# A change to a kernel

A Trainium2 kernel in raw Bass. Each change is traced through the code before it is run; then its result is given, and at the end why.

## The inputs

From the reference program:

~~~python
D_MODEL = 1024
BATCH = 1
SEQ = 512
DEPTH = 2
DEC_BATCH = 8
DEC_SEQ = 8
PAST_LEN = 2048
PAGE_SIZE = 128
MIX = D_MODEL
N_MIXERS = 4
GROUP_W = MIX // N_MIXERS
HEAD_DIM = 64
HEADS = GROUP_W // HEAD_DIM
CHUNK = 128
ROPE_BASE = 10000.0
FORGET_BIAS = 3.0
MOE_GROUPS = 4
EXPERTS_PER_GROUP = 4
N_EXPERTS = MOE_GROUPS * EXPERTS_PER_GROUP
TOP_K_IN_GROUP = 2
D_EXPERT = D_MODEL // 4
ALPHA = (2 * DEPTH) ** 0.25
BETA = (8 * DEPTH) ** -0.25
LN_EPS = 1e-5
RMS_EPS = 1e-6
COL_NAMES = ('a_u', 'a_v', 'b_q', 'b_k', 'b_v', 'b_g', 'c_q', 'c_k', 'c_v', 'c_o', 'c_i', 'c_f', 'd_q', 'd_k', 'd_v', 'd_f')
COL_WIDTHS = (GROUP_W,) * 10 + (HEADS, HEADS) + (GROUP_W,) * 3 + (HEADS,)
D_IN = sum(COL_WIDTHS)
VALUE_COLS = ('b_v', 'c_v', 'd_v')
kernel_name = 'hymba_style_hybrid_decoder_step'
~~~

The reference program's inputs, by name, type and shape:

~~~text
x_prompt: float32 [1, 512, 1024]
x_sample: float32 [8, 8, 1024]
cache_k: float32 [2, 160, 128, 4, 64]
cache_v: float32 [2, 160, 128, 4, 64]
cache_logf: float32 [2, 160, 128, 4]
page_table: int32 [8, 16]
state_ret: float32 [2, 8, 4, 64, 64]
state_mlstm_c: float32 [2, 8, 4, 64, 64]
state_mlstm_n: float32 [2, 8, 4, 64]
state_mlstm_m: float32 [2, 8, 4]
w_in: float32 [2, 1024, 3340]
b_in: float32 [2, 3340]
w_s: float32 [2, 4, 128, 128]
b_s: float32 [2, 4, 128]
g_mix: float32 [2, 1024]
w_out: float32 [2, 1024, 1024]
ln1_g: float32 [2, 1024]
ln1_b: float32 [2, 1024]
w_rg: float32 [2, 1024, 4]
b_rg: float32 [2, 4]
w_re: float32 [2, 4, 1024, 4]
b_re: float32 [2, 4, 4]
w1: float32 [2, 16, 1024, 256]
w3: float32 [2, 16, 1024, 256]
w2: float32 [2, 16, 256, 1024]
ln2_g: float32 [2, 1024]
ln2_b: float32 [2, 1024]
~~~

## The kernel

This version passes the check below. Parts that the changes do not touch are left out, as marked.

~~~python
import numpy as np
from contextlib import ExitStack
import concourse.bass as bass
from concourse import mybir
from concourse.alu_op_type import AluOpType as ALU
F32 = mybir.dt.float32
U32 = mybir.dt.uint32
I32 = mybir.dt.int32
ACT = mybir.ActivationFunctionType
AX = mybir.AxisListType
P = 128
D_MODEL = 1024
SEQ = 512
DEPTH = 2
DEC_BATCH = 8
DEC_SEQ = 8
PAST_LEN = 2048
PAGE_SIZE = 128
N_PAGES = PAST_LEN // PAGE_SIZE
N_POOL = (5 * DEC_BATCH * N_PAGES) // 4
HEADS = 4
HD = 64
GW = HEADS * HD
PAIRS = HEADS // 2
EXPERTS = 16
GROUPS = 4
D_EXPERT = D_MODEL // 4
ALPHA = (2 * DEPTH) ** 0.25
LN_EPS = 1e-5
RMS_EPS = 1e-6
SCALE = HD ** -0.5
KD = D_MODEL // P
NT = SEQ // P + 1
NP = NT - 1
NS = DEC_BATCH * DEC_SEQ
TOK = SEQ + NS
TOP_K = 2
BLOCK = P
MORE = TOP_K * TOK // (BLOCK + 1)
MORE_PER_EXPERT = -(-TOK // BLOCK) - 1
N_BLOCKS = EXPERTS + MORE
assert MORE % 2 == 0
KPP = PAST_LEN // P
RPP = PAGE_SIZE // KPP
BP = DEC_BATCH // 2
NEG = -1e30
RESET = -3e38
# ... lines 48 to 53 left out
D_IN = _at
SLAB = 512
N_SLABS = -(-D_IN // SLAB)
MERGED = ("a_u", "b_q", "c_q", "d_q")
def make_tables():
# ... lines 59 to 67 left out
    def put(name, a):
        a = np.asarray(a, np.float64)
        a = a.reshape(a.shape[0], -1)
        full = np.zeros((P, a.shape[1]), f)
        full[:a.shape[0]] = a.astype(f)
        parts.append((name, full))
# ... lines 74 to 112 left out
    put("c_dec_s", np.tile(np.exp(log_g * DEC_SEQ), (P, 1)))
# ... lines 114 to 121 left out
    put("rank", np.tile(np.arange(GROUPS, 0, -1), (P, 1)))
    put("before", s < t)
    e = np.arange(EXPERTS)
    put("first_row", np.tile(e * BLOCK, (P, 1)))
    put("more_row", np.tile(EXPERTS * BLOCK - BLOCK - e * BLOCK, (P, 1)))
    put("count", np.tile(np.arange(MORE), (P, 1)))
    put("experts", np.tile(e, (P, 1)))
# ... lines 129 to 133 left out
TABLE_COLS, TABLES = make_tables()
class Due:
    def __init__(self):
        self.n = {}
    def __call__(self, sem, k=1):
        self.n[sem.name] = self.n.get(sem.name, 0) + k
        return self.n[sem.name]
def b3(ap, n):
    return ap.unsqueeze(2).to_broadcast([ap.shape[0], ap.shape[1], n])
def rep(ap, n):
    return ap.unsqueeze(1).to_broadcast([ap.shape[0], n, ap.shape[1]])
def decoder(nc, d):
    ctx = ExitStack()
    with ctx:
        def sb(name, shape, dt=F32):
            return ctx.enter_context(nc.sbuf_tensor(name, shape, dt))
        signals = []
        def sig(name):
            s = ctx.enter_context(nc.semaphore(name))
            signals.append(s)
            return s
        tab = sb("tab", [P, TABLES.shape[1]])
        def T(name, n=P):
            at, w = TABLE_COLS[name]
            return tab[0:n, at:at + w]
# ... lines 159 to 163 left out
        vbuf = sb("vbuf", [P, KPP * GW])
# ... lines 165 to 180 left out
        xd = nc.dram_tensor("expert_in", (N_BLOCKS * BLOCK, D_MODEL), F32, kind="Internal").ap()
        yd = nc.dram_tensor("expert_out", (N_BLOCKS * BLOCK, D_MODEL), F32, kind="Internal").ap()
        ps = ctx.enter_context(nc.psum_tensor("ps", [P, 8, SLAB], F32))
        zt = z[:, :].rearrange("p (t c) -> p t c", t=NT)
        xTv = xT[:, :].rearrange("p (k n) -> p k n", k=KD)
        def Z(t, name, n=P, w=GW):
            c = COLS[name]
            return zt[0:n, t, c:c + w]
        def Zall(name, w=GW):
            c = COLS[name]
            return zt[:, :, c:c + w]
        cut = [0]
        def stat(w):
            cut[0] += w
            assert cut[0] <= 600, cut[0]
            return small[:, cut[0] - w:cut[0]]
        def carve(tensor, start, *dims):
            n = int(np.prod(dims))
            v = tensor[:, start:start + n]
            if len(dims) == 2:
                v = v.rearrange("p (a b) -> p a b", b=dims[1])
            if len(dims) == 3:
                v = v.rearrange("p (a b c) -> p a b c", b=dims[1], c=dims[2])
            return v
# ... lines 205 to 232 left out
        NK = KPP + 1
        HQ = HEADS * DEC_SEQ
# ... lines 235 to 253 left out
        yg = carve(z, 0, NT, TOP_K, D_MODEL)
        moe_small = carve(z, 10240, 2000)
        r_at = [0]
        def rview(*dims):
            n = int(np.prod(dims))
            r_at[0] += n
            assert r_at[0] <= 2000
            return carve(moe_small, r_at[0] - n, *dims)
        r_gm, r_gw, r_v1, r_v2, r_vd, r_ex, r_w1, r_w2, r_m = [rview(NT) for _ in range(9)]
        r_goh, r_gd, r_ge, r_el, r_oh1, r_oh2, r_e2l = [rview(NT, 4) for _ in range(7)]
        r_t16 = rview(NT, GROUPS, 4)
        r_hot = [rview(NT, EXPERTS) for _ in range(TOP_K)]
        r_pick = rview(NT, EXPERTS)
        r_pos, r_row = rview(NT, EXPERTS), rview(NT, EXPERTS)
        r_tot, r_nb, r_cum, r_more = [rview(EXPERTS) for _ in range(4)]
        r_owner3 = rview(MORE, EXPERTS)
        r_plan = rview(N_BLOCKS + 1)
        r_even = rview(MORE // 2)
        r_rowf = rview(NT, TOP_K)
        w13 = [ring[:, s, :].rearrange("p (w k f) -> p w k f", w=2, k=KD) for s in range(2)]
        w2 = [ring[:, 2, s * 2048:(s + 1) * 2048].rearrange("p (f n) -> p f n", f=2) for s in range(2)]
        slab = [ring[:, s, :].rearrange("p (k n) -> p k n", k=KD) for s in range(3)]
        CACHE_STEPS = 8 * (DEC_BATCH + 1)
        MT, BC, NEW = 260, 388, 420
        CU = HEADS * (HD + 1)
        rows = [P] * NP + [NS]
        tiles = range(NT)
        s_tab = ctx.enter_context(nc.semaphore("tables_loaded"))
        s_x0 = ctx.enter_context(nc.semaphore("tokens_loaded"))
        s_zero = ctx.enter_context(nc.semaphore("tails_zeroed"))
        s_idx = ctx.enter_context(nc.semaphore("rows_numbered"))
        s_fill = ctx.enter_context(nc.semaphore("expert_in_filled"))
        with nc.Block() as block:
            @block.sync
            def _(sp):
                sp.dma_start(tab[:, :], d["tables"]).then_inc(s_tab, 16)
                for i in range(N_PAGES):
                    sp.dma_start(pages[i * RPP:(i + 1) * RPP, :],
                                 d["page_table"][:, i:i + 1].rearrange("b o -> o b").to_broadcast([RPP, DEC_BATCH]),
                                 allow_slow_non_contiguous=True).then_inc(s_tab, 16)
                sp.dma_start(x[:, 0:NP, :], d["x_prompt"].rearrange("o (t p) n -> p (o t) n", p=P)).then_inc(s_x0, 16)
                sp.dma_start(x[0:NS, NP, :], d["x_sample"].rearrange("b s n -> (b s) n")).then_inc(s_x0, 16)
                sp.wait_ge(s_zero, 1)
                sp.wait_ge(s_x0, 32)
            @block.vector
            def _(dve):
                dve.memset(zero[:, :], 0.0).then_inc(s_zero, 1)
                dve.memset(x[NS:P, NP, :], 0.0)
                dve.memset(zt[NS:P, NP, :], 0.0)
                dve.wait_ge(s_tab, 16 * (1 + N_PAGES))
                dve.tensor_scalar(idx_f[:, :], pages[:, :], float(RPP), T("sub_row"), ALU.mult, ALU.add).then_inc(s_idx, 1)
# ... lines 305 to 325 left out
        chain_v = sig("chain_v")
# ... lines 327 to 397 left out
        e_ym = sig("e_ym")
        e_tot = sig("e_tot")
        rms_s = sig("rms_s")
        rms_r = sig("rms_r")
        merged = sig("merged")
        m_ps = sig("m_ps")
        m_sb = sig("m_sb")
        wout_in = sig("wout_in")
        o_ps = sig("o_ps")
        o_var = sig("o_var")
        o_rstd = sig("o_rstd")
        ln_n = sig("ln_n")
        ln_par = sig("ln_par")
        h_ps = sig("h_ps")
        sil_sb = sig("sil_sb")
        y_ps = sig("y_ps")
        w13_in0 = sig("w13_in0")
        w13_in1 = sig("w13_in1")
        w2_in0 = sig("w2_in0")
        w2_in1 = sig("w2_in1")
        r_ps = sig("r_ps")
        r_w = sig("r_w")
        r_exp = sig("r_exp")
        r_lg = sig("r_lg")
        r_e2 = sig("r_e2")
# ... lines 423 to 426 left out
        y_init = sig("y_init")
        y_free = sig("y_free")
        r_picked = sig("r_picked")
        r_pos_ps = sig("r_pos_ps")
# ... lines 431 to 440 left out
        k_in = [ctx.enter_context(nc.semaphore(f"k_gathered{i}")) for i in range(2)]
        v_in = ctx.enter_context(nc.semaphore("v_gathered"))
        l_in = ctx.enter_context(nc.semaphore("logf_gathered"))
        x_sent = ctx.enter_context(nc.semaphore("tokens_sent"))
        y_back = [ctx.enter_context(nc.semaphore(f"outputs_back{t}")) for t in range(NT)]
# ... lines 446 to 480 left out
        def v4(ap):
            return ap.rearrange("p t (h e) -> p t h e", h=HEADS)
        def th(ap, a=NT):
            return ap.rearrange("p (t h) -> p t h", t=a)
        def over_e(ap4, n=HD):
            return ap4.unsqueeze(3).to_broadcast([*ap4.shape, n])
        def heads(ap, w=HD):
            return ap.rearrange("p (h e) -> p h e", e=w)
        def by_par(ap):
            return ap.rearrange("p (b a) e -> p a b e", a=2)
        with nc.Fori(0, DEPTH) as layer:
            L = bass.ds(layer, 1)
            with nc.Block() as block:
                @block.sync
                def _(sp):
                    sp.dma_start(vbuf[:, 0:D_IN], d["b_in"][L, :].to_broadcast([P, D_IN])).then_inc(bias_in, 16)
                    w_in_l = d["w_in"][L].rearrange("o (k p) c -> p (o k) c", p=P)
                    w_slab = (w_slab0, w_slab1, w_slab2)
                    def load_slab(g):
                        w = min(SLAB, D_IN - g * SLAB)
                        sp.dma_start(slab[g % 3][:, :, 0:w], w_in_l[:, :, g * SLAB:g * SLAB + w]).then_inc(w_slab[g % 3], 16)
                    for g in range(3):
                        load_slab(g)
                    with sp.If(layer < 1):
                        for rows_d in (xd, yd):
                            sp.dma_start(rows_d.rearrange("(p a) (c n) -> p (a c) n", p=P, n=P),
                                         zero[:, :].unsqueeze(1).to_broadcast([P, N_BLOCKS * D_MODEL // P, P])).then_inc(s_fill, 16)
                    ws_l = d["w_s"][L].rearrange("o h t s -> t (o h) s")
                    bs_l = d["b_s"][L].rearrange("o h t -> t (o h)")
# ... lines 510 to 533 left out
                    for i, name in enumerate(("ln1_g", "ln1_b", "ln2_g", "ln2_b")):
                        sp.dma_start(vbuf[:, i * D_MODEL:(i + 1) * D_MODEL],
                                     d[name][L, :].to_broadcast([P, D_MODEL])).then_inc(ln_par, 16)
                    sp.wait_ge(m_ps, 2 * NT)
                    sp.dma_start(wr[:, :, 0:GROUPS], d["w_rg"][L].rearrange("o (k p) g -> p (o k) g", p=P)).then_inc(r_w, 16)
# ... lines 539 to 545 left out
                    def load_w13(e, s):
                        sp.dma_start(w13[s][:, 0], d["w1"][e].rearrange("o (p k) f -> p (o k) f", p=P)).then_inc(w13_in[s], 16)
                        sp.dma_start(w13[s][:, 1], d["w3"][e].rearrange("o (p k) f -> p (o k) f", p=P)).then_inc(w13_in[s], 16)
                    def load_w2(e, s):
                        sp.dma_start(w2[s], d["w2"][e].rearrange("o (p f) n -> p (o f) n", p=P)).then_inc(w2_in[s], 16)
                    def expert_of(k):
                        return bass.ds(layer * EXPERTS + sp.value_load(plan[0:1, bass.ds(k, 1)], min_val=0, max_val=EXPERTS - 1), 1)
# ... lines 553 to 566 left out
                @block.gpsimd
                def _(pool):
                    ck = d["cache_k"].rearrange("l n (a b) h e -> (l n a) (b h e)", b=KPP // 2)
                    cv = d["cache_v"].rearrange("l n (a b) h e -> (l n a) (b h e)", b=KPP)
                    cl = d["cache_logf"].rearrange("l n (a b) h -> (l n a) (b h)", b=KPP)
                    def gather(to, table, b, sem):
                        pool.indirect_dma_start(to, None, table, bass.IndirectOffsetOnAxis(idx_u[:, b:b + 1], 0)).then_inc(sem, 16)
                    pool.wait_ge(idx_set, 2)
                    def gather_keys(b, half):
                        w = KPP * GW // 2
                        pool.indirect_dma_start(kbuf[:, half * w:(half + 1) * w], None, ck,
                                                bass.IndirectOffsetOnAxis(idx_k[:, half, b:b + 1], 0)).then_inc(k_in[half], 16)
                    for half in range(2):
                        gather_keys(0, half)
                    pool.wait_ge(z_sb, NT * N_SLABS)
                    gather(vbuf[:, :], cv, 0, v_in)
                    for b in range(DEC_BATCH):
                        gather(lfg[:, b, :, :].rearrange("p a b -> p (a b)"), cl, b, l_in)
                    for b in range(DEC_BATCH):
                        if b < DEC_BATCH - 1:
                            for half in range(2):
                                pool.wait_ge(e_kps, 8 * b + 4 * (half + 1))
                                gather_keys(b + 1, half)
                        if b > 0:
                            pool.wait_ge(e_pv, b)
                            gather(vbuf[:, :], cv, b, v_in)
                    pool.wait_ge(s_fill, 32)
                    pool.wait_ge(planned, 1)
                    for t in tiles:
                        n = rows[t]
                        for c in range(TOP_K):
                            pool.indirect_dma_start(xd, bass.IndirectOffsetOnAxis(rows_u[0:n, t, c:c + 1], 0), x[0:n, t, :], None).then_inc(x_sent, 16)
                    pool.wait_ge(y_stored, 1)
                    for t in tiles:
                        n = rows[t]
                        for c in range(TOP_K):
                            pool.indirect_dma_start(yg[0:n, t, c, :], None, yd, bass.IndirectOffsetOnAxis(rows_u[0:n, t, c:c + 1], 0)).then_inc(y_back[t], 16)
                @block.scalar
                def _(act):
                    due = Due()
                    own = Due()
                    def link(ins):
                        ins.then_inc(chain_a, 1)
                        act.wait_ge(chain_a, own(chain_a))
                    def f(out, in_, fn, **kw):
                        return nc.scalar.activation(out, in_, fn, **kw)
                    def rsqrt(out, in_, eps, scale, sem):
                        link(f(out, in_, ACT.Ln, scale=scale, bias=eps))
                        f(out, out, ACT.Exp, scale=-0.5).then_inc(sem, 1)
                    def store(out, in_, **kw):
                        act.dma_start(out, in_, **kw).then_inc(stored, 16)
                        own(stored, 16)
                    for i in range(2 * NT):
                        t, hf = i // 2, i % 2
                        act.wait_ge(xT_ps, i + 1)
                        f(xTv[:, 4 * hf:4 * hf + 4, t * P:t * P + rows[t]], ps[:, 4 + i % 3, 0:4 * rows[t]].rearrange("p (k n) -> p k n", k=4),
                          ACT.Copy).then_inc(xT_sb, 1)
                    act.wait_ge(z_sb, NT * 1)
                    f(zt[:, :, 0:2 * GW], zt[:, :, 0:2 * GW], ACT.Gelu_apprx_tanh).then_inc(gelu_done, 1)
# ... lines 626 to 641 left out
                    link(f(fe, fa, ACT.Exp))
                    f(fe, fe, ACT.Ln, bias=1.0).then_inc(f_exp, 1)
                    act.wait_ge(f_gates, 1)
                    store(d["logf_prompt"][L].rearrange("o a (t p) h -> p (o a t) h", p=P), th(lf)[:, 0:NP, HEADS:])
                    store(d["logf_sample"][L].rearrange("o b t h -> (o b t) h"), th(lf)[0:NS, NP, HEADS:])
                    act.wait_ge(e_T, 1)
                    f(kTn, ps[:, 0, 2 * NS:4 * NS].rearrange("p (a n) -> p a n", a=2), ACT.Copy).then_inc(e_Tsb, 1)
                    def copy_scores(r):
                        act.wait_ge(e_row, 2 * r + 2)
                        if r >= 2:
                            act.wait_ge(e_s, r - 1)
                        f(srow[r % 2][0:HQ], ps[0:HQ, 1, :], ACT.Copy).then_inc(e_rsb, 1)
                    def cache_step(u):
                        i, g = u // 8, u % 8
                        if i < DEC_BATCH:
                            act.wait_ge(e_kps, u + 1)
                            if u >= 2:
                                act.wait_ge(e_row, u - 1)
                            f(kTs[u % 2], ps[:, 0, :], ACT.Copy).then_inc(e_ksb, 1)
                            if g in (2, 4, 6):
                                copy_scores(4 * i + g // 2 - 1)
                        if g == 6 and i > 0:
                            act.wait_ge(e_xs, i)
                            if i > 2:
                                act.wait_ge(e_pv, i - 2)
                            f(pp[(i - 1) % 2], xs[(i - 1) % 2], ACT.Exp).then_inc(e_p, 1)
                        if g == 7 and i < DEC_BATCH:
                            copy_scores(4 * i + 3)
                    steps = iter(range(CACHE_STEPS))
                    def cache_steps(n):
                        for _ in range(n):
                            cache_step(next(steps))
                    for t in tiles:
                        n = rows[t]
                        act.wait_ge(b_T, t + 1)
                        src = ps[:, 4, 0:4 * n].rearrange("p (a n) -> p a n", a=4)
                        f(qkT[:, 0:2, 0:n], src[:, 0:2], ACT.Copy).then_inc(b_Tsb, 1)
                        f(qkT[:, 2:4, 0:n], src[:, 2:4], ACT.Copy, scale=SCALE).then_inc(b_Tsb, 1)
                        cache_steps(3 if t < NP else 3 + HEADS)
                        if t == NP - 1:
# ... lines 682 to 689 left out
                    for t in tiles:
                        n = rows[t]
                        act.wait_ge(c_T, t + 1)
                        src = ps[:, 4, 0:4 * n].rearrange("p (a n) -> p a n", a=4)
                        f(qkT[:, 0:2, 0:n], src[:, 0:2], ACT.Copy).then_inc(c_Tsb, 1)
                        f(qkT[:, 2:4, 0:n], src[:, 2:4], ACT.Copy, scale=SCALE).then_inc(c_Tsb, 1)
                        if t > 0:
                            act.wait_ge(c_up, t)
                        else:
                            act.wait_ge(c_free, 1)
                        f(vx[0:n, :, 0:HD], heads(Z(t, "c_v", n)), ACT.Copy).then_inc(c_vx, 1)
                        cache_steps(1)
                        act.wait_ge(c_t, t + 1)
                        for h in range(HEADS):
                            c = t * HEADS + h
                            f(wexp[0:n, h, 0:n], wexp[0:n, h, 0:n], ACT.Exp, bias=gi[0:n, c:c + 1]).then_inc(c_w, 1)
                        cache_steps(2)
                        act.wait_ge(c_mt, t + 1)
                        f(we[0:n], wx[0:n], ACT.Exp).then_inc(c_exps, 1)
                        act.wait_ge(c_gin, t + 1)
                        f(ge[0:n], gx[0:n], ACT.Exp).then_inc(c_gs, 1)
                        cache_steps(3 if t < NP else 2 + HEADS)
                        if t == NP - 1:
# ... lines 713 to 728 left out
                    for t in range(NP):
                        act.wait_ge(d_T, t + 1)
                        src = ps[:, 4 + 2 * (t % 2), :].rearrange("p (a n) -> p a n", a=4)
                        f(qTa[:, :, t * P:(t + 1) * P], src[:, 0:2], ACT.Copy, scale=SCALE).then_inc(d_Tsb, 1)
                        f(kTa[:, :, t * P:(t + 1) * P], src[:, 2:4], ACT.Copy).then_inc(d_Tsb, 1)
                        if t % 2:
                            cache_steps(1)
                    cache_steps(1)
                    act.wait_ge(rs_out, 16 * DEC_BATCH)
                    for m in range(NP * HEADS + 1):
# ... lines 739 to 743 left out
                        if m > 0:
                            w = (m - 1) // HEADS + 1
                            act.wait_ge(d_pT, m)
                            f(pT[(m - 1) % 2][:, 0:w, :], ps[:, 5, 0:w * P].rearrange("p (a n) -> p a n", n=P),
                              ACT.Copy).then_inc(d_pTsb, 1)
                        if m < NP * HEADS:
                            cache_steps(1)
# ... lines 751 to 753 left out
                    for at in (slice(0, 3 * NT * HEADS), slice(3 * NT * HEADS, 4 * NT * HEADS)):
                        act.wait_ge(rms_s, due(rms_s))
                        rsqrt(n_sum[:, at], n_sum[:, at], T("rms_eps"), 1.0 / HD, rms_r)
                    def layer_norm(t):
                        n = rows[t]
                        act.wait_ge(o_var, due(o_var))
                        rsqrt(lnr[0:n, 0:1], lnmv[0:n, 1:2], T("ln_eps", n), 1.0, o_rstd)
                    for i in range(2 * NT):
# ... lines 762 to 765 left out
                        f(xTv[:, 4 * hf:4 * hf + 4, t * P:t * P + rows[t]], ps[:, 4 + i % 3, 0:4 * rows[t]].rearrange("p (k n) -> p k n", k=4),
                          ACT.Copy).then_inc(xT_sb, 1)
                    act.wait_ge(r_lg, 1)
                    f(r_ge, r_gd, ACT.Exp).then_inc(r_exp, 1)
                    act.wait_ge(r_e2, 1)
                    f(r_ex, r_vd, ACT.Exp).then_inc(r_e2x, 1)
                    act.wait_ge(planned, 1)
                    last_pair = act.value_load(plan[0:1, N_BLOCKS:N_BLOCKS + 1], min_val=EXPERTS // 2 - 1, max_val=N_BLOCKS // 2 - 1)
                    act.wait_ge(x_sent, layer * (16 * NT * TOP_K) + 16 * NT * TOP_K)
                    xg_in, y_out = (xg_in0, xg_in1), (y_out0, y_out1)
                    def load_block(k, s):
                        act.dma_start(xg[s], xd[bass.ds(k * BLOCK, BLOCK), :]).then_inc(xg_in[s], 16)
                    def turn_block(k2, s):
                        for hf in range(2):
                            act.wait_ge(xgT_ps, k2 + (hf + 1))
                            f(xgT[s][:, 4 * hf:4 * hf + 4, :], ps[:, hf, :].rearrange("p (k n) -> p k n", k=4), ACT.Copy).then_inc(xgT_sb, 1)
                    def act_block(i, k, s, more, turn):
                        if more:
                            load_block(k + 2, s)
                        act.wait_ge(h_ps, k + 1)
                        f(sil[s], ps[:, 2 + s, 0:2 * BLOCK], ACT.Silu).then_inc(sil_sb, 1)
                        if turn:
                            turn_block(k * 2 + 2, 1 - s)
                        act.wait_ge(y_ps, k + 1)
                        act.wait_ge(y_out[s], i * 16 + 16)
                        f(yo[s][:, SLAB:], ps[:, 5 + 2 * s, :], ACT.Copy).then_inc(y_sb, 1)
                        act.wait_ge(y_sb, k * 2 + 5)
                        act.dma_start(yd[bass.ds(k * BLOCK, BLOCK), :], yo[s]).then_inc(y_out[s], 16)
# ... lines 794 to 798 left out
                    with act.Fori(0, last_pair) as i:
                        act_block(i, i * 2, 0, True, True)
                        act_block(i, i * 2 + 1, 1, True, True)
                    lp = last_pair
                    act_block(lp, lp * 2, 0, False, True)
                    act_block(lp, lp * 2 + 1, 1, False, False)
                    for s in range(2):
                        act.wait_ge(y_out[s], last_pair * 16 + 32)
                    act.sem_inc(y_stored, 1)
                    for t in tiles:
                        f(x[0:rows[t], t, :], x[0:rows[t], t, :], ACT.Copy, scale=ALPHA).then_inc(y_init, 1)
                    for t in tiles:
                        layer_norm(t)
                    act.wait_ge(stored, own(stored, 0))
                @block.vector
                def _(dve):
                    due = Due()
                    own = Due()
                    V = nc.vector
                    def link(ins, sem=None):
                        sem = sem or chain_v
                        ins.then_inc(sem, 1)
                        dve.wait_ge(sem, own(sem))
                    def tt(out, a, b, op):
                        return V.tensor_tensor(out, a, b, op)
# ... lines 824 to 891 left out
                    def sample_queries(name):
                        link(V.tensor_copy(qd2[0:NS].rearrange("p h (r e) -> p h r e", r=2),
                                           heads(Z(NP, name, NS)).unsqueeze(2).to_broadcast([NS, HEADS, 2, HD])), qm_q)
                        dve.wait_ge(qm_ps, due(qm_ps))
                        for bp in range(BP):
                            m = tt(qm[:, bp], ps[:, 4, 0:GW].rearrange("p (h n) -> p h n", h=HEADS),
                                   rep(T("seq_of")[:, bp * NS:(bp + 1) * NS], HEADS), ALU.mult)
                        m.then_inc(qm_sb, 1)
                    def sample_keys(w):
                        for h in range(HEADS):
                            if h > 0:
                                dve.wait_ge(km_used, due(km_used))
                            tt(km[0:NS], rep(kd[0:NS, h * HD:(h + 1) * HD], DEC_BATCH), b3(T("in_seq", NS), HD), ALU.mult).then_inc(km_sb, 1)
                            cache_steps(1)
                        due(km_used)
                        dve.wait_ge(km_used, own(km_used, HEADS))
# ... lines 908 to 923 left out
                    link(m)
                    dve.wait_ge(l_in, layer * (16 * DEC_BATCH) + 16 * DEC_BATCH)
                    link(V.tensor_reduce(sufp.rearrange("p (b h) -> p b h", h=HEADS), lfg.rearrange("p b k h -> p b h k"), AX.X, ALU.add), e_tot)
                    dve.wait_ge(e_cumps, 1)
# ... lines 928 to 930 left out
                    def finish_sequence(i):
                        dve.wait_ge(e_pv, i + 1)
                        link(V.reciprocal(prec[0:HQ, 0:1], ps[0:HQ, 3, GW:GW + 1]))
                        V.scalar_tensor_tensor(ym[0:HQ, i], ps[0:HQ, 3, 0:GW], prec[0:HQ, 0:1], T("own_head", HQ), ALU.mult, ALU.mult).then_inc(e_ym, 1)
                    def cache_step(u):
# ... lines 936 to 938 left out
                        X = xs[i % 2]
                        if g == 0:
# ... lines 941 to 944 left out
                            S = ps[:, 2, :].rearrange("p (k h t) -> p (k h) t", h=HEADS, t=DEC_SEQ)
# ... lines 946 to 963 left out
                    def cache_steps(n):
                        for _ in range(n):
                            cache_step(next(steps))
# ... lines 967 to 1082 left out
                    def d_finish(c):
                        dve.wait_ge(d_o, HEADS * (c + 1))
                        dve.wait_ge(d_exp, HEADS * (c + 1))
                        at = slice(c * HEADS, (c + 1) * HEADS)
                        link(V.reciprocal(drec[:, at], rsum[:, at]))
                        tt(heads(Z(c, "d_q")), heads(ps[:, 7, 0:GW]), b3(drec[:, at], HD), ALU.mult).then_inc(d_y, 1)
# ... lines 1089 to 1114 left out
                    def head_norm(a):
                        y = v4(Zall(MERGED[a]))
                        link(tt(y, y, over_e(th(n_sum[:, a * NT * HEADS:(a + 1) * NT * HEADS])), ALU.mult))
# ... lines 1118 to 1131 left out
                    for i in range(2 * NT):
# ... lines 1133 to 1135 left out
                        tt(xTv[:, 4 * hf:4 * hf + 4, t * P:t * P + n], ps[:, 4 + i % 4, 0:4 * n].rearrange("p (k n) -> p k n", k=4),
                           b3(gmix[:, 4 * hf:4 * hf + 4], n), ALU.mult).then_inc(m_sb, 1)
                    def layer_norm(t, gcol_, src):
                        n = rows[t]
                        X = src[0:n, t, :]
                        for hf in range(2):
                            m = V.bn_stats(lnst[0:n, 6 * hf:6 * hf + 6], X[:, hf * 512:hf * 512 + 512])
                        link(m)
                        link(V.bn_aggr(lnmv[0:n, :], lnst[0:n, :]), o_var)
                        dve.wait_ge(o_rstd, due(o_rstd))
                        link(V.tensor_scalar(X, X, lnmv[0:n, 0:1], lnr[0:n, 0:1], ALU.subtract, ALU.mult))
                        g = gcol_ * D_MODEL
                        link(tt(X, X, vbuf[0:n, g:g + D_MODEL], ALU.mult))
                        link(tt(x[0:n, t, :], X, vbuf[0:n, g + D_MODEL:g + 2 * D_MODEL], ALU.add), ln_n)
# ... lines 1150 to 1161 left out
                    NR = GROUPS + EXPERTS
                    tt(rt[:, 0:NP, :], ps[:, 7, 0:NP * NR].rearrange("p (t c) -> p t c", t=NP), rep(br, NP), ALU.add)
                    link(tt(rt[0:NS, NP, :], ps[0:NS, 7, NP * NR:NT * NR], br[0:NS], ALU.add))
                    def first_max(v, vmax, hot):
                        link(V.tensor_reduce(vmax, v, AX.X, ALU.max))
                        link(tt(hot, v, over(vmax), ALU.is_equal))
                        link(tt(hot, hot, rank, ALU.mult))
                        link(V.tensor_reduce(r_m, hot, AX.X, ALU.max))
                        link(tt(hot, hot, over(r_m), ALU.is_equal))
                    def over(v):
                        return b3(v, 4)
# ... lines 1173 to 1187 left out
                    link(V.tensor_scalar(r_w1, r_ex, 1.0, None, ALU.add))
                    link(V.reciprocal(r_w1, r_w1))
                    link(tt(r_w1, r_w1, r_gw, ALU.mult))
                    link(tt(r_w2, r_w1, r_ex, ALU.mult))
                    for hot, oh in zip(r_hot, (r_oh1, r_oh2)):
                        m = tt(hot.rearrange("p t (g e) -> p t g e", g=GROUPS), r_goh.unsqueeze(3).to_broadcast([P, NT, GROUPS, 4]),
                               oh.unsqueeze(2).to_broadcast([P, NT, GROUPS, 4]), ALU.mult)
                    link(m)
                    link(tt(r_pick, r_hot[0], r_hot[1], ALU.add), r_picked)
                    dve.wait_ge(r_pos_ps, 1)
                    V.memset(r_pos[:, NP:NT, :], 0.0)
                    V.tensor_copy(r_pos[:, 0:NP, :], ps[:, 1, 0:NP * EXPERTS].rearrange("p (t e) -> p t e", t=NP))
                    link(V.tensor_copy(r_tot, ps[:, 1, NT * EXPERTS:(NT + 1) * EXPERTS]))
                    V.tensor_copy(r_pos[0:NS, NP, :], ps[0:NS, 1, NP * EXPERTS:NT * EXPERTS])
                    link(V.tensor_scalar(r_nb, r_tot, float(BLOCK), None, ALU.is_gt))
                    for c in range(2, MORE_PER_EXPERT + 1):
                        link(V.scalar_tensor_tensor(r_nb, r_tot, float(c * BLOCK), r_nb, ALU.is_gt, ALU.add))
                    link(V.tensor_tensor_scan(r_cum, T("ones")[:, 0:EXPERTS], r_nb, 0.0, ALU.mult, ALU.add))
                    V.tensor_copy(r_plan[:, 0:EXPERTS], T("experts"))
                    link(tt(r_owner3, rep(r_cum, MORE), b3(T("count"), EXPERTS), ALU.is_le))
                    link(V.tensor_reduce(r_plan[:, EXPERTS:N_BLOCKS], r_owner3, AX.X, ALU.add))
                    V.tensor_scalar(r_plan[:, EXPERTS:N_BLOCKS], r_plan[:, EXPERTS:N_BLOCKS], float(EXPERTS - 1), None, ALU.min)
                    link(tt(r_even, r_cum[:, EXPERTS - 1:EXPERTS].to_broadcast([P, MORE // 2]), T("count")[:, 0:MORE:2], ALU.is_gt))
                    link(V.tensor_reduce(r_plan[:, N_BLOCKS:], r_even, AX.X, ALU.add))
                    link(V.tensor_scalar(r_plan[:, N_BLOCKS:], r_plan[:, N_BLOCKS:], float(EXPERTS // 2 - 1), None, ALU.add))
                    V.tensor_copy(plan[:, :], r_plan[0:1, :])
# ... lines 1214 to 1222 left out
                    dve.wait_ge(planned, 1)
                    last_pair = dve.value_load(plan[0:1, N_BLOCKS:N_BLOCKS + 1], min_val=EXPERTS // 2 - 1, max_val=N_BLOCKS // 2 - 1)
                    def dve_block(k, i, s):
                        dve.wait_ge(sil_sb, k + 1)
                        tt(hT[s].rearrange("p a n -> p (a n)"), sil[s], ps[:, 2 + s, 2 * BLOCK:], ALU.mult).then_inc(hT_sb, 1)
                        dve.wait_ge(y_ps, k + 1)
                        dve.wait_ge((y_out0, y_out1)[s], i * 16 + 16)
                        V.tensor_copy(yo[s][:, 0:SLAB], ps[:, 4 + 2 * s, :]).then_inc(y_sb, 1)
                    dve.sem_inc(y_sb, 3)
                    with dve.Fori(0, last_pair + 1) as i:
                        dve_block(i * 2, i, 0)
                        dve_block(i * 2 + 1, i, 1)
                    for t in tiles:
                        n = rows[t]
                        dve.wait_ge(y_init, t + 1)
                        dve.wait_ge(y_back[t], layer * (16 * TOP_K) + 16 * TOP_K)
                        for c, w in enumerate((r_w1, r_w2)):
                            link(V.scalar_tensor_tensor(x[0:n, t, :], yg[0:n, t, c, :], w[0:n, t:t + 1], x[0:n, t, :], ALU.mult, ALU.add))
                        layer_norm(t, 2, x)
                @block.tensor
                def _(pe):
                    due = Due()
                    mm = nc.tensor.matmul
                    tr = nc.tensor.transpose
                    idn = T("ident")
                    def turn_x(t, base):
                        n = rows[t]
                        for hf in range(2):
                            i = 2 * t + hf
                            if i >= 3:
                                pe.wait_ge(xT_sb, base + i - 2)
                            for k in range(4):
                                c = (4 * hf + k) * P
                                m = tr(ps[:, 4 + i % 3, k * n:(k + 1) * n], x[0:n, t, c:c + P], idn[0:n, 0:n])
                            m.then_inc(xT_ps, 1)
# ... lines 1258 to 1293 left out
                    def turn_qk(t, q, k, bank, sem):
                        n = rows[t]
                        for a, name in enumerate((q, q, k, k)):
                            c = COLS[name] + a % 2 * P
                            m = tr(ps[:, bank, a * n:(a + 1) * n], zt[0:n, t, c:c + P], idn[0:n, 0:n])
                        m.then_inc(sem, 1)
                    def scores(t, sem):
                        n = rows[t]
                        for pair in range(PAIRS):
                            for par in range(2):
                                at = slice(par * HD, (par + 1) * HD)
                                m = mm(ps[0:n, 6 + par, pair * n:(pair + 1) * n], qkT[at, 2 + pair, 0:n], qkT[at, pair, 0:n], start=True, stop=True)
                        m.then_inc(sem, 1)
                    def sample_queries():
                        pe.wait_ge(qm_q, due(qm_q))
                        for h in range(HEADS):
                            m = tr(ps[:, 4, h * NS:(h + 1) * NS], qd2[0:NS, h, :], idn[0:NS, 0:NS])
                        m.then_inc(qm_ps, 1)
# ... lines 1312 to 1328 left out
                    def sample_update(w, val, place):
                        for h in range(HEADS):
                            pe.wait_ge(km_sb, due(km_sb))
                            for bp in range(BP):
                                m = mm(place(bp, h), km[0:NS, 2 * bp:2 * bp + 2, :].rearrange("p a b -> p (a b)"), val(h), start=True, stop=True)
                            m.then_inc(km_used, 1)
                            cache_steps(1)
# ... lines 1336 to 1350 left out
                    def cache_scores(u):
                        r, pair = u // 2, u % 2
                        pe.wait_ge(e_ksb, u + 1)
                        if pair == 0 and r >= 1:
                            pe.wait_ge(e_rsb, r)
                        mm(ps[0:HQ, 1, :], qz[:, pair, r // 4, :], kTs[u % 2], start=(pair == 0), stop=(pair == 1)).then_inc(e_row, 1)
                    def turn_scores(r):
                        pe.wait_ge(e_rsb, r + 1)
                        if r % 4 == 0 and r > 0:
                            pe.wait_ge(e_pm, r // 4)
                        for a in range(4):
                            k = r % 4 * 4 + a
                            m = tr(ps[:, 2, k * HQ:(k + 1) * HQ], srow[r % 2][0:HQ, a * P:(a + 1) * P], idn[0:HQ, 0:HQ])
                        m.then_inc(e_s, 1)
                    def cache_values(j):
                        pe.wait_ge(v_in, layer * (16 * DEC_BATCH) + 16 * (j + 1))
                        pe.wait_ge(e_p, j + 1)
                        for k in range(KPP):
                            mm(ps[0:HQ, 3, 0:GW], pp[j % 2][:, k, :], vv[:, k, :], start=(k == 0), stop=False)
                        c = COLS["d_v"]
                        mm(ps[0:HQ, 3, 0:GW], pp[j % 2][0:NS, KPP, :], zt[0:NS, NP, c:c + GW], start=False, stop=True)
                        pe.wait_ge(e_lf, j + 1)
                        mm(ps[0:HQ, 3, GW:GW + 1], ptot, T("ones")[:, 0:1], start=True, stop=True).then_inc(e_pv, 1)
# ... lines 1374 to 1410 left out
                    def cache_steps(n):
                        for _ in range(n):
                            cache_step(next(steps))
# ... lines 1414 to 1437 left out
                    for t in tiles:
                        n = rows[t]
                        W = HD + 1
# ... lines 1441 to 1479 left out
                    for h in range(HEADS):
                        pe.wait_ge(d_dg, h + 1)
                        if h >= 2:
                            pe.wait_ge(d_ncr, h - 1)
                        mm(ps[:, 5 + 2 * (h % 2), :], T("ones"), dg[h % 2].rearrange("p a b -> p (a b)"), start=True, stop=True).then_inc(d_row, 1)
                    pe.wait_ge(d_Tsb, 2 * NP)
                    def logits(m_):
                        c, h = m_ // HEADS, m_ % HEADS
                        w = (c + 1) * P
                        at = slice(h % 2 * HD, (h % 2 + 1) * HD)
                        if m_ >= 2:
                            pe.wait_ge(d_lgx, m_ - 1)
                        mm(ps[:, 4 + 2 * (m_ % 2), 0:w], qTa[at, h // 2, c * P:(c + 1) * P], kTa[at, h // 2, 0:w], start=True, stop=False)
                        mm(ps[:, 4 + 2 * (m_ % 2), c * P:w], idn, T("neg_q"), start=False, stop=True).then_inc(d_lg, 1)
                    def values(m_):
                        c, h = m_ // HEADS, m_ % HEADS
                        pe.wait_ge(d_pTsb, m_ + 1)
                        if c >= 1 and h == 0:
                            pe.wait_ge(d_y, c)
                        v = COLS["d_v"] + h * HD
                        for s in range(c + 1):
                            m = mm(ps[:, 7, h * HD:(h + 1) * HD], pT[m_ % 2][:, s, :], zt[:, s, v:v + HD], start=(s == 0), stop=(s == c))
                        m.then_inc(d_o, 1)
# ... lines 1503 to 1523 left out
                    for i in range(2 * NT):
                        t, hf = i % NT, i // NT
                        n = rows[t]
                        if t == 0:
                            pe.wait_ge(merged, hf + 1)
                        if i >= 4:
                            pe.wait_ge(m_sb, i - 3)
# ... lines 1531 to 1537 left out
                    NR = GROUPS + EXPERTS
                    def router(t):
                        n = rows[t]
                        pe.wait_ge(xT_sb, 2 * (NT + t + 1))
                        for k in range(KD):
                            m = mm(ps[0:n, 7, t * NR:(t + 1) * NR], xTv[:, k, t * P:t * P + n], wr[:, k, :], start=(k == 0), stop=(k == KD - 1))
                        m.then_inc(r_ps, 1)
# ... lines 1545 to 1553 left out
                        if t == 1:
                            pe.wait_ge(r_w, 16 * 7)
                        if t >= 1:
                            pe.wait_ge(ln_n, t)
                            turn_x(t - 1, 2 * NT)
                        if t >= 2:
                            router(t - 2)
                    pe.wait_ge(ln_n, NT)
                    turn_x(NP, 2 * NT)
                    router(NP - 1)
                    router(NP)
                    pe.wait_ge(r_picked, 1)
                    for t in tiles:
                        n = rows[t]
                        out = ps[0:n, 1, t * EXPERTS:(t + 1) * EXPERTS]
                        for c in range(t):
                            mm(out, T("ones")[:, 0:n], r_pick[:, c, :], start=(c == 0), stop=False)
                        mm(out, T("before", n)[:, 0:n], r_pick[0:n, t, :], start=(t == 0), stop=True)
                    for t in tiles:
                        m = mm(ps[:, 1, NT * EXPERTS:(NT + 1) * EXPERTS], T("ones", rows[t]), r_pick[0:rows[t], t, :], start=(t == 0), stop=(t == NP))
                    m.then_inc(r_pos_ps, 1)
                    pe.wait_ge(planned, 1)
                    last_pair = pe.value_load(plan[0:1, N_BLOCKS:N_BLOCKS + 1], min_val=EXPERTS // 2 - 1, max_val=N_BLOCKS // 2 - 1)
                    def pe_turn(i, s):
                        pe.wait_ge((xg_in0, xg_in1)[s], i * 16 + 16)
                        for hf in range(2):
                            for k in range(4):
                                m = tr(ps[:, hf, k * P:(k + 1) * P], xg[s][:, 4 * hf + k::KD], idn)
                            m.then_inc(xgT_ps, 1)
                    def pe_h(i, k, s):
                        pe.wait_ge((w13_in0, w13_in1)[s], i * 32 + 32)
                        pe.wait_ge(xgT_sb, k * 2 + 2)
                        for w in range(2):
                            for c in range(2):
                                at = (2 * w + c) * BLOCK
                                for q in range(KD):
                                    m = mm(ps[:, 2 + s, at:at + BLOCK], w13[s][:, w, q, c::2], xgT[s][:, q, :], start=(q == 0), stop=(q == KD - 1))
                        m.then_inc(h_ps, 1)
                    def pe_y(i, k, s):
                        pe.wait_ge((w2_in0, w2_in1)[s], i * 16 + 16)
                        pe.wait_ge(hT_sb, k + 1)
                        pe.wait_ge(y_sb, k * 2 + 1)
                        for hf in range(2):
                            for c in range(2):
                                m = mm(ps[:, 4 + 2 * s + hf, :], hT[s][:, c, :], w2[s][:, c, hf * SLAB:(hf + 1) * SLAB], start=(c == 0), stop=(c == 1))
                        m.then_inc(y_ps, 1)
# ... lines 1600 to 1619 left out
            def _(sp):
                sp.dma_start(d["y_prompt"].rearrange("o (t p) n -> p (o t) n", p=P), x[:, 0:NP, :]).then_inc(s_x0, 16)
                sp.dma_start(d["y_sample"].rearrange("b s n -> (b s) n"), x[0:NS, NP, :]).then_inc(s_x0, 16)
                sp.wait_ge(s_x0, 64)
_INS = ["x_prompt", "x_sample", "cache_k", "cache_v", "cache_logf", "page_table", "state_ret", "state_mlstm_c",
        "state_mlstm_n", "state_mlstm_m", "w_in", "b_in", "w_s", "b_s", "g_mix", "w_out", "ln1_g", "ln1_b",
        "w_rg", "b_rg", "w_re", "b_re", "w1", "w3", "w2", "ln2_g", "ln2_b"]
_KV = (HEADS, HD)
_OUTS = [("y_prompt", (1, SEQ, D_MODEL)), ("y_sample", (DEC_BATCH, DEC_SEQ, D_MODEL)),
# ... lines 1629 to 1636 left out
def kernel(**inputs):
# ... lines 1638 to 1641 left out
    for name in _INS + ["tables"]:
# ... lines 1643 to 1646 left out
        d[name] = nc.dram_tensor("in_" + name, a.shape, mybir.dt.from_np(a.dtype), kind="ExternalInput").ap()
    for name, shape in _OUTS:
        d[name] = nc.dram_tensor("out_" + name, shape, F32, kind="ExternalOutput").ap()
# ... lines 1650 to 1653 left out
~~~

## The check

Each version is built for the chip and then run in the instruction-level simulator with its race detector on. The run must end, and the outputs must be finite and agree with the reference within bounds. A version can fail by a data race, a semaphore race, a deadlock, NaN or inf, wrong values, a read of memory that it has not written, or a refusal by the build. The simulator fills memory that was never written with NaN and refuses most reads of bytes that still belong to an earlier tile. The race detector takes semaphore waits and drains, with what follows from them, as order. Queue order serves between TensorE's matmuls and transposes, except in the row-tile case below; on another engine it does not order a compute instruction's write after an earlier compute instruction's read, whatever the distance. It also counts as data races, when nothing orders them, two engines on one PSUM bank and 32-partition quadrant, reads included; two matmuls from different row tiles of one tiling mode into one bank and quadrant; and two Pool instructions in which different Q7 cores both read or both write the same 16 partitions, the cores being counted from each operand's start partition. A wait on an engine's compute instruction covers its earlier compute instructions. Most reads of SBUF or PSUM bytes last written under another tensor's name are refused, padding included.

## Change 1, to the kernel above

~~~diff
--- before.py
+++ after.py
@@ -265,7 +265,9 @@
         r_hot = [rview(NT, EXPERTS) for _ in range(TOP_K)]
         r_pick = rview(NT, EXPERTS)
         r_pos, r_row = rview(NT, EXPERTS), rview(NT, EXPERTS)
-        r_tot, r_nb, r_cum, r_more = [rview(EXPERTS) for _ in range(4)]
+        r_sums = rview(NT, EXPERTS)
+        r_nb, r_cum, r_more = [rview(EXPERTS) for _ in range(3)]
+        n_stats, n_mv, n_rs = rview(NT, 12), rview(NT, 2), rview(NT, 2)
         r_owner3 = rview(MORE, EXPERTS)
         r_plan = rview(N_BLOCKS + 1)
         r_even = rview(MORE // 2)
@@ -407,6 +409,10 @@
         o_var = sig("o_var")
         o_rstd = sig("o_rstd")
         ln_n = sig("ln_n")
+        n_var = sig("n_var")
+        n_normed = sig("n_normed")
+        n_scaled = sig("n_scaled")
+        n_done = sig("n_done")
         ln_par = sig("ln_par")
         h_ps = sig("h_ps")
         sil_sb = sig("sil_sb")
@@ -601,6 +607,10 @@
                         n = rows[t]
                         for c in range(TOP_K):
                             pool.indirect_dma_start(yg[0:n, t, c, :], None, yd, bass.IndirectOffsetOnAxis(rows_u[0:n, t, c:c + 1], 0)).then_inc(y_back[t], 16)
+                    for t in tiles:
+                        n = rows[t]
+                        pool.wait_ge(n_scaled, t + 1)
+                        pool.tensor_tensor(x[0:n, t, :], x[0:n, t, :], vbuf[0:n, 3 * D_MODEL:4 * D_MODEL], ALU.add).then_inc(n_done, 1)
                 @block.scalar
                 def _(act):
                     due = Due()
@@ -808,7 +818,13 @@
                     for t in tiles:
                         f(x[0:rows[t], t, :], x[0:rows[t], t, :], ACT.Copy, scale=ALPHA).then_inc(y_init, 1)
                     for t in tiles:
-                        layer_norm(t)
+                        n = rows[t]
+                        act.wait_ge(n_var, t + 1)
+                        rstd = n_rs[0:n, t, 0:1]
+                        link(f(rstd, n_mv[0:n, t, 1:2], ACT.Ln, bias=T("ln_eps", n)))
+                        link(f(rstd, rstd, ACT.Exp, scale=-0.5))
+                        link(f(n_rs[0:n, t, 1:2], n_mv[0:n, t, 0:1], ACT.Copy, scale=rstd))
+                        f(x[0:n, t, :], x[0:n, t, :], ACT.Identity, scale=rstd, bias=n_rs[0:n, t, 1:2]).then_inc(n_normed, 1)
                     act.wait_ge(stored, own(stored, 0))
                 @block.vector
                 def _(dve):
@@ -1197,8 +1213,12 @@
                     dve.wait_ge(r_pos_ps, 1)
                     V.memset(r_pos[:, NP:NT, :], 0.0)
                     V.tensor_copy(r_pos[:, 0:NP, :], ps[:, 1, 0:NP * EXPERTS].rearrange("p (t e) -> p t e", t=NP))
-                    link(V.tensor_copy(r_tot, ps[:, 1, NT * EXPERTS:(NT + 1) * EXPERTS]))
-                    V.tensor_copy(r_pos[0:NS, NP, :], ps[0:NS, 1, NP * EXPERTS:NT * EXPERTS])
+                    V.tensor_copy(r_sums, ps[:, 1, 2 * P:2 * P + NT * EXPERTS].rearrange("p (t e) -> p t e", t=NT))
+                    link(V.tensor_copy(r_pos[0:NS, NP, :], ps[0:NS, 1, NP * EXPERTS:NT * EXPERTS]))
+                    for t in range(1, NT):
+                        tt(r_pos[:, t, :], r_pos[:, t, :], r_sums[:, t - 1, :], ALU.add)
+                        link(tt(r_sums[:, t, :], r_sums[:, t, :], r_sums[:, t - 1, :], ALU.add))
+                    r_tot = r_sums[:, NP, :]
                     link(V.tensor_scalar(r_nb, r_tot, float(BLOCK), None, ALU.is_gt))
                     for c in range(2, MORE_PER_EXPERT + 1):
                         link(V.scalar_tensor_tensor(r_nb, r_tot, float(c * BLOCK), r_nb, ALU.is_gt, ALU.add))
@@ -1232,13 +1252,22 @@
                     with dve.Fori(0, last_pair + 1) as i:
                         dve_block(i * 2, i, 0)
                         dve_block(i * 2 + 1, i, 1)
-                    for t in tiles:
-                        n = rows[t]
-                        dve.wait_ge(y_init, t + 1)
-                        dve.wait_ge(y_back[t], layer * (16 * TOP_K) + 16 * TOP_K)
-                        for c, w in enumerate((r_w1, r_w2)):
-                            link(V.scalar_tensor_tensor(x[0:n, t, :], yg[0:n, t, c, :], w[0:n, t:t + 1], x[0:n, t, :], ALU.mult, ALU.add))
-                        layer_norm(t, 2, x)
+                    for t in range(NT + 1):
+                        if t < NT:
+                            n = rows[t]
+                            dve.wait_ge(y_init, t + 1)
+                            dve.wait_ge(y_back[t], layer * (16 * TOP_K) + 16 * TOP_K)
+                            for c, w in enumerate((r_w1, r_w2)):
+                                link(V.scalar_tensor_tensor(x[0:n, t, :], yg[0:n, t, c, :], w[0:n, t:t + 1], x[0:n, t, :], ALU.mult, ALU.add))
+                            for hf in range(2):
+                                m = V.bn_stats(n_stats[0:n, t, 6 * hf:6 * hf + 6], x[0:n, t, hf * 512:hf * 512 + 512])
+                            link(m)
+                            link(V.bn_aggr(n_mv[0:n, t, :], n_stats[0:n, t, :]))
+                            V.tensor_scalar(n_mv[0:n, t, 0:1], n_mv[0:n, t, 0:1], -1.0, None, ALU.mult).then_inc(n_var, 1)
+                        if t > 0:
+                            n = rows[t - 1]
+                            dve.wait_ge(n_normed, t)
+                            tt(x[0:n, t - 1, :], x[0:n, t - 1, :], vbuf[0:n, 2 * D_MODEL:3 * D_MODEL], ALU.mult).then_inc(n_scaled, 1)
                 @block.tensor
                 def _(pe):
                     due = Due()
@@ -1563,15 +1592,11 @@
                     router(NP - 1)
                     router(NP)
                     pe.wait_ge(r_picked, 1)
-                    for t in tiles:
-                        n = rows[t]
-                        out = ps[0:n, 1, t * EXPERTS:(t + 1) * EXPERTS]
-                        for c in range(t):
-                            mm(out, T("ones")[:, 0:n], r_pick[:, c, :], start=(c == 0), stop=False)
-                        mm(out, T("before", n)[:, 0:n], r_pick[0:n, t, :], start=(t == 0), stop=True)
-                    for t in tiles:
-                        m = mm(ps[:, 1, NT * EXPERTS:(NT + 1) * EXPERTS], T("ones", rows[t]), r_pick[0:rows[t], t, :], start=(t == 0), stop=(t == NP))
-                    m.then_inc(r_pos_ps, 1)
+                    W = NP * EXPERTS
+                    mm(ps[:, 1, 0:W], T("before"), r_pick[:, 0:NP, :].rearrange("p t e -> p (t e)"), start=True, stop=True)
+                    mm(ps[0:NS, 1, W:W + EXPERTS], T("before", NS)[:, 0:NS], r_pick[0:NS, NP, :], start=True, stop=True)
+                    mm(ps[:, 1, 2 * P:2 * P + W], T("ones"), r_pick[:, 0:NP, :].rearrange("p t e -> p (t e)"), start=True, stop=True)
+                    mm(ps[:, 1, 2 * P + W:2 * P + W + EXPERTS], T("ones", NS), r_pick[0:NS, NP, :], start=True, stop=True).then_inc(r_pos_ps, 1)
                     pe.wait_ge(planned, 1)
                     last_pair = pe.value_load(plan[0:1, N_BLOCKS:N_BLOCKS + 1], min_val=EXPERTS // 2 - 1, max_val=N_BLOCKS // 2 - 1)
                     def pe_turn(i, s):
~~~

### Trace

1. The diff, hunk by hunk.
 - Views: `r_tot` (16) becomes `r_sums` (5x16); `n_stats`, `n_mv` and `n_rs` are added, all inside `moe_small` in `z`.
 - Semaphores `n_var`, `n_normed`, `n_scaled` and `n_done` come from `sig`.
 - Pool: an in-place bias add on `x`, tile by tile.
 - ACT: the final `layer_norm(t)` is replaced by Ln, Exp, Copy and Identity.
 - DVE planning: `r_sums` is copied from PSUM bank 1, the `r_tot` copy and its link go, the link moves to the tail copy of `r_pos`, and a prefix loop is added.
 - DVE tail: statistics, negated mean, scale, skewed by one tile.
 - PE: four matmuls into bank 1 replace the accumulation chains.

2. Space. NT = 5, MORE = 1152 // 129 = 8, N_BLOCKS = 24. The old sum is 45 + 140 + 80 + 160 + 80 + 160 + 64 + 128 + 25 + 4 + 10 = 896. The new one adds 64 for `r_sums` and 60 + 10 + 10, giving 1040. That is below the asserted 2000, and `carve` reserves those 2000 columns already.

3. PE operands. `r_pick[:, 0:NP, :]` flattens to 64 adjacent columns. With W = 64 the outputs are columns 0:64, 64:80 on 64 rows, 256:320 and 320:336 of bank 1, all under 512. `T("ones")` already serves as a 128-wide stationary operand for `d_row`. `T("before", NS)[:, 0:NS]` is 64x64 and matches the 64 rows of the moving operand.

4. Can one `start=True` destroy another result? The Trainium skill's PSUM page says that `first_mm` clears status bits and not data, over the bank in the written quadrants. None of the four adds to an earlier one, so every value survives. The K = 64 matmuls both start at partition 0, so they share a row position. The increment on the last matmul covers the other three.

5. Does `W = NP * EXPERTS` disturb another use of `W`? The name is already assigned as `W = HD + 1` in an earlier loop of the same function. The printed closures run after this point (`pe_turn`, `pe_h`, `pe_y`) do not use it.

6. Prefix values. Trip t = 1: `r_pos[1] += r_sums[0]`, then `r_sums[1] += r_sums[0]`, linked. Trip t = 2 reads the cumulative `r_sums[1]`. Trip t = 4 adds the four full tiles, and `r_sums[4]` becomes the total that `r_tot` names. The two instructions of a trip write different bytes and only share a read of `r_sums[t-1]`. Rows 64 to 127 of tile 4 now hold sums instead of zero, but the scatters use `rows_u[0:n]`. The arithmetic equals the old one.

7. Order inside the copy sequence. Before the change it was: `V.memset(r_pos[:, NP:NT, :], 0.0)`, the copy of tiles 0 to 3, `link(V.tensor_copy(r_tot, ...))`, then `V.tensor_copy(r_pos[0:NS, NP, :], ...)`. The link's wait stood between the memset and the tail copy, and a wait on an engine's compute instruction covers its earlier compute instructions.
 Now it is: memset, copy of tiles 0 to 3, unlinked copy to `r_sums`, then `link(V.tensor_copy(r_pos[0:NS, NP, :], ...))`.

8. Do the memset and the tail copy overlap? The memset covers partitions 0..127 of `r_pos` columns 64:80; the tail copy covers partitions 0..63 of the same columns. They write the same bytes.
 What orders them? The nearest earlier wait is `dve.wait_ge(r_pos_ps, 1)`, ahead of the memset. The next is the link on the tail copy itself, which acts after that copy issues. Neither instruction between carries a wait or drain. The check counts waits and drains as order, with queue order granted to TensorE; for the other engines it says expressly that even a write after a read is not ordered. It does not mention a write after a write separately, but nothing it accepts as order stands between these two. The skill's VectorE page likewise says that the pipeline drain is not a data-visibility fence. This pair is therefore an unordered overlapping write, met in layer 0.

9. Remaining places: DVE tail. At t = 0 DVE waits `y_init` 1 and `y_back[0]`, links both weighted adds, links the two `bn_stats` (columns 0:6 and 6:12), links `bn_aggr`, and negates the mean with `n_var` = 1. At t = 1 it does the same for tile 1, then waits `n_normed` 1 and scales tile 0. At t = 5 it waits `n_normed` 5 and scales tile 4. ACT needs only `n_var` t + 1, posted before DVE waits on tile t, so there is no cycle.

10. ACT. `n_rs[..., 0]` becomes exp(-0.5 ln(var + eps)), `n_rs[..., 1]` becomes -mean times that, and Identity gives (x - mean) * rstd. Each of the three small steps is linked before its reader. The in-place write of `x` follows the `bn_stats` reads through `n_var`. Per-partition scale and bias operands are what the skill's ScalarE page describes for ACTIVATE.

11. Pool. `pool.wait_ge(n_scaled, t + 1)` orders each add after DVE's scale. Both inputs are SBUF and all operands start at partition 0, so each core stays on its own rows. `vbuf` columns 3072:4096 hold `ln2_b`, inside the width of 4096. DVE's wait on `ln_par` lies in left-out lines and is not guessed at.

12. Does anything wait on `n_done`? No printed line does. The last add precedes the end of the `nc.Block()` and the clearing of `signals`, whose lines are left out. Whether block exit drains Pool is not printed, so this stays a lesser open risk.

13. Weighing. The norm pipeline, prefix sums and matmuls agree with the old arithmetic. The moved link leaves the memset and tail copy of `r_pos` as two DVE writes to the same bytes with no wait between them. This is the same on every schedule and comes before the layer's tail, so it ranks above `n_done`. The doubt is whether the detector grants queue order to write after write on VectorE. The forecast is a data race.

Verdict before the run: it fails with a data race (chance of passing: 30 in 100).

### Result

The version failed with a data race.

~~~text
RaceCondition: Single-core race (core 0)
WRITE(z) without proper synchronization with prior op WRITE(z) which is DVE instruction #556, but this WRITE is only synchronized with DVE instructions through #555.
Prior Instruction I-2688 : DVE Memset wait:S[r_pos_ps]>=1 out=[dt.float32@z_set+10809:[[16700, 128], [1, 16]]] mode=Const constant=0 
Current Instruction I-2691 : DVE TensorCopy out=[dt.float32@z_set+10809:[[16700, 64], [1, 16]]] in=[dt.float32@ps_set+576:[[4096, 64], [1, 16]]]  update:S[chain_v]++1
~~~

## Trying a fix

Step 8 found it. Memset I-2688, DVE #556, and tail copy I-2691 both write `r_pos` tile 4, `z` column 10809 = 10745 + 64, while the copy is ordered only through #555. Linking the `r_sums` copy restores the old wait's place; the tail copy stays linked for the loop.

~~~diff
--- before.py
+++ after.py
@@ -1214,5 +1214,5 @@
                     V.memset(r_pos[:, NP:NT, :], 0.0)
                     V.tensor_copy(r_pos[:, 0:NP, :], ps[:, 1, 0:NP * EXPERTS].rearrange("p (t e) -> p t e", t=NP))
-                    V.tensor_copy(r_sums, ps[:, 1, 2 * P:2 * P + NT * EXPERTS].rearrange("p (t e) -> p t e", t=NT))
+                    link(V.tensor_copy(r_sums, ps[:, 1, 2 * P:2 * P + NT * EXPERTS].rearrange("p (t e) -> p t e", t=NT)))
                     link(V.tensor_copy(r_pos[0:NS, NP, :], ps[0:NS, 1, NP * EXPERTS:NT * EXPERTS]))
                     for t in range(1, NT):
~~~

The wait on the `r_sums` copy covers the memset before it, so the tail copy becomes an ordered write. `link` counts its own increment on `chain_v`, so later counts stay consistent. Each trip of the prefix loop ends in a link, which also covers its unlinked add. The open risk is `n_done`, which no printed line waits on, beside faults in the norm tail that the first one may have hidden; a pass is likelier than not. Chance of passing: 80 in 100.

The patched version passed the check.

The pass confirms that the one missing wait was the fault and that no second one lay behind it in the simulator; the patched version was not run on a chip. The patch cures the fault: the tail copy now starts only after the memset has finished. A link on the copy of tiles 0 to 3 would order the pair too, but was not run.

## Why change 1 failed

The rule comes from the check: waits and drains, with what follows from them, give order, and among compute instructions queue order serves only between TensorE's matmuls and transposes, except for two from different row tiles of one tiling mode into one bank and quadrant. The run applies this to a write after a write. Before the change, `link(V.tensor_copy(r_tot, ...))` protected the pair, because its wait covered the earlier memset.

On a chip the harm is likely nil: the Trainium skill's PSUM page calls the VectorE queue strict FIFO, and its VectorE page reports that one intervening operation removed the measured stale reads, while two copies intervene here. Those measurements are of reads after writes, so this stays an inference, not run.

The trace in hindsight. The forecast was right, and for the reported cause. Steps 7 and 8 decided it, and both hold. The recount agrees: 896 columns before, 1040 after, 24 blocks, and outputs at columns 0:64, 64:80, 256:320 and 320:336 of bank 1. The result settles the doubt of steps 8 and 13: the detector grants VectorE no queue order for a write after a write. Step 12's open `n_done`, which rested on left-out lines, stands unchanged in the patched version, so no simulator fault follows from it. Step 11 left the `ln_par` wait to left-out lines; the pass shows no objection there.

To carry over. When a link is moved or removed in a run of VectorE or ScalarE instructions, list every earlier read and write that its wait covered. For each later access to overlapping bytes where at least one of the two writes, such as a memset followed by a partial copy, check that another wait or drain in between still covers the earlier one.
